# A change to a kernel

A Trainium2 kernel in Tile. Each change is traced through the code before it is run; then its result is given, and at the end why.

## The inputs

From the reference program:

~~~python
D_MODEL = 1024
BATCH = 1
SEQ = 256
DEPTH = 1
POOL_WINDOWS = (2, 4, 8, 16)
POOL_GROUPS = len(POOL_WINDOWS)
POOL_WIDTH = D_MODEL // 2
POOL_GROUP_DIM = POOL_WIDTH // POOL_GROUPS
ATTN_HEADS = 8
HEAD_DIM = 64
ATTN_WIDTH = ATTN_HEADS * HEAD_DIM
MOBA_BLOCK = 256
MOBA_TOPK = 3
MOBA_Q_CHUNK = 64
ROPE_THETA = 500000.0
ROT_DIM = HEAD_DIM // 4
N_BRANCHES = 2
IN_PROJ_WIDTH = POOL_WIDTH + 3 * ATTN_WIDTH + N_BRANCHES * D_MODEL
PEER_HEADS = 8
PEER_NKEYS = 128
PEER_EXPERTS = PEER_NKEYS * PEER_NKEYS
PEER_QDIM = 256
PEER_HALF = PEER_QDIM // 2
PEER_TOPK = 16
PEER_TOKEN_CHUNK = 128
EPS = 1e-6
NEG = -1e30
CHUNK = 64
N_HEADS_A = 8
N_HEADS_B = 8
D_A = N_HEADS_A * HEAD_DIM
D_B = N_HEADS_B * HEAD_DIM
D_MIX = D_A + D_B
N_LEFT_CHUNKS = 8
BAND_CHUNKS = N_LEFT_CHUNKS + 1
REL_CLIP = 128
Q_BLOCK = 128
D_FF = 2816
CONV_WIDTH = 3
LN_EPS = 1e-5
DEEPNORM_ALPHA = (2.0 * DEPTH) ** 0.25
DEEPNORM_BETA = (8.0 * DEPTH) ** -0.25
PROJ_COLS = 3 * D_A + N_HEADS_A + 3 * D_B
def setup_inputs(seed=0):
    out = dict(first_inputs(seed))
    for name, value in second_inputs(seed + 1).items():
        if name != "x":
            out[name + "_2"] = value
    return out
def setup_inputs(seed=0):
    import zlib
    import numpy as np
    out = dict(_drawn_inputs(seed))
    spreads = {}
    factors = {'b_ada': 4.549,
     'norm_mix_g': 8.0,
     'pool_scale': 3.049,
     'norm_ffn_g': 18.483,
     'norm_final_g': 2.731,
     'b_forget_2': 37.784,
     'rel_bias_2': 3.541,
     'ln1_b_2': 2.828,
     'conv_b_2': 6.493,
     'ln2_b_2': 2.839}
    for name, (base, spread) in spreads.items():
        noise = np.random.default_rng([zlib.crc32(name.encode()), seed]).standard_normal(out[name].shape)
        drawn = base * np.exp(spread * noise) if base else spread * noise
        out[name] = __import__('jax').numpy.asarray(drawn.astype(out[name].dtype))
    for name, factor in factors.items():
        out[name] = (out[name] * factor).astype(out[name].dtype)
    return out
~~~

## The kernel

This version passes the check below. Parts that the changes do not touch are left out, as marked.

~~~python
from contextlib import ExitStack
import concourse.bass as bass
import concourse.tile as tile
from concourse import mybir
from concourse._compat import with_exitstack
F32 = mybir.dt.float32
F32R = mybir.dt.float32r
I32 = mybir.dt.int32
U32 = mybir.dt.uint32
AF = mybir.ActivationFunctionType
OP = mybir.AluOpType
AX = mybir.AxisListType
T, D = 256, 1024
KC = D // 128
NKEY = 128
NH, K = 8, 16
BIG = 1e30
EPS = 1e-6
LN_EPS = 1e-5
ALPHA = 2.0 ** 0.25
D_FF = 2816
FC = D_FF // 128
class Weights:
    def __init__(self, nc, pool, blocks, raw_ahead, split_ahead):
        self.nc, self.pool, self.blocks = nc, pool, blocks
        self.raw_ahead, self.split_ahead = raw_ahead, split_ahead
        self.raw, self.parts, self.ring, self.n_raw, self.n_split = {}, {}, set(), 0, 0
        self.elsewhere = set()
        self.limit, self.queue = len(blocks), nc.sync
    def _tile(self, i, tag, dt, bufs):
        a, b = self.blocks[i][1]
        t = self.pool.tile([128, 1056], dt, tag=tag, name=tag, bufs=bufs)
        return t[:, :a * b].rearrange("p (a b) -> p a b", a=a)
    def _split(self, i):
        raw = self.raw[i]
        if not self.blocks[i][2]:
            self.parts[i] = raw
            return
        hi = self._tile(i, "hi", F32R, self.split_ahead)
        lo = self._tile(i, "lo", F32R, self.split_ahead)
        self.nc.scalar.copy(hi, raw)
        self.nc.vector.tensor_tensor(lo, raw, hi.bitcast(F32), op=OP.subtract)
        self.parts[i] = (hi, lo)
        self.ring.discard(i)
    def place(self, i, t):
        a, b = self.blocks[i][1]
        self.raw[i] = t[:, :a * b].rearrange("p (a b) -> p a b", a=a)
        self.queue.dma_start(self.raw[i], self.blocks[i][0])
    def prefetch(self, upto=None):
        upto = min(len(self.blocks) if upto is None else upto, self.limit)
        while self.n_raw < upto and (self.n_raw in self.elsewhere or len(self.ring) < self.raw_ahead):
            i = self.n_raw
            if i not in self.elsewhere:
                self.raw[i] = self._tile(i, "raw", F32, self.raw_ahead)
                self.queue.dma_start(self.raw[i], self.blocks[i][0])
                self.ring.add(i)
            self.n_raw += 1
    def ensure(self, first, upto):
        self.ring = {i for i in self.ring if i >= first}
        self.prefetch()
        while self.n_split < min(upto, self.n_raw):
            self._split(self.n_split)
            self.n_split += 1
            self.prefetch()
    def get(self, i, ahead=None):
        self.ensure(i, i + (ahead or self.split_ahead))
        return self.parts.pop(i)
class Steps:
    def __init__(self, *gens):
        self.gens = list(gens)
    def run(self, n=1):
        for _ in range(n):
            while self.gens:
                try:
                    next(self.gens[0])
                    break
                except StopIteration:
                    self.gens.pop(0)
    def drain(self):
        while self.gens:
            self.run()
@with_exitstack
def fused_blocks_kernel(ctx: ExitStack, tc: tile.TileContext, a, out: bass.AP):
    nc = tc.nc
    ctx.enter_context(tc.manual_schedule())
    const = ctx.enter_context(tc.tile_pool(name="const", bufs=1))
    big = ctx.enter_context(tc.tile_pool(name="big", bufs=1))
    wpool = ctx.enter_context(tc.tile_pool(name="wpool", bufs=1))
    ps = ctx.enter_context(tc.tile_pool(name="ps", bufs=1, space=bass.MemoryType.PSUM))
    def slot(tag, name, dt=F32):
        return big.tile([128, 2064 if tag in "CD" else 2048], dt, tag=tag, name=name)[:, 0:2048]
    def slot3(tag, name, a_, dt=F32):
        return slot(tag, name, dt).rearrange("p (a b) -> p a b", a=a_)
    mm_pool = []
    def open_mm():
        mm_es = ExitStack()
        mm_pool[:] = [mm_es, mm_es.enter_context(tc.tile_pool(name="mm", bufs=2, space=bass.MemoryType.PSUM))]
    def close_mm():
        mm_pool[0].close()
    def mm_tile():
        return mm_pool[1].tile([128, 512], F32, tag="mm", name="mm")
    def aux_tile(name="aux"):
        return ps.tile([128, 512], F32, tag="aux", name=name, bufs=2)
    def mm3(o, lh, ll, rh, rl, first, last):
        nc.tensor.matmul(o, lh, rh, start=first, stop=False)
        nc.tensor.matmul(o, lh, rl, start=False, stop=False)
        nc.tensor.matmul(o, ll, rh, start=False, stop=last)
    def keep_clock(o, x, n):
        for _ in range(n):
            nc.tensor.matmul(o, x[:, 0, 0:128], x[:, 0:2, :], start=True, stop=True)
    def split(hi, lo, src):
        nc.scalar.copy(hi, src)
        nc.vector.tensor_tensor(lo, src, hi.bitcast(F32), op=OP.subtract)
    blocks, W = [], {}
    def block(src, shape, do_split=True):
        blocks.append((src, shape, do_split))
        return len(blocks) - 1
    def cols(key, w, c0, n):
        src = w[:, c0:c0 + n].rearrange("(k p) f -> p k f", p=128)
        W[key] = [block(src[:, k:k + 4], (4, n)) for k in range(0, w.shape[0] // 128, 4)]
    def add_dot(n):
        W["dot", n] = block(a["w_ada_t"][n * 128:(n + 1) * 128].rearrange("p (o f) -> p o f", o=1), (1, 1024), False)
    def add_ada(g, kc, half):
        c0 = g * 2048 + half * 1024
        W["ada", g, kc, half] = block(a["w_ada"][0][kc * 128:(kc + 1) * 128, c0:c0 + 1024]
                                      .rearrange("p (o f) -> p o f", o=2), (2, 512), False)
    def in_block(j, g):
        src = a["w_in"][0][g * 512:(g + 1) * 512, j * 256:(j + 1) * 256].rearrange("(k p) f -> p k f", p=128)
        W.setdefault(("in", j), []).append(block(src, (4, 256)))
    FIRST, ADA_STEPS = (2, 3, 4, 5, 6, 7), (2, 2)
    for g in range(2):
        for kc in range(4 * g, 4 * g + 4):
            add_dot(8 + kc)
            add_dot(kc)
        for j in FIRST:
            in_block(j, g)
    later = [(g, kc, half) for g in (1, 2) for kc in range(KC) for half in range(2)]
    for j in (0, 1, 8, 9, 10, 11, 12, 13, 14, 15):
        for g in range(2):
            in_block(j, g)
            for _ in range(min(ADA_STEPS[g], len(later))):
                add_ada(*later.pop(0))
    for j in range(4):
# ... lines 144 to 150 left out
    for c0 in in2_order:
# ... lines 152 to 164 left out
    ws = Weights(nc, wpool, blocks, 7, 6)
    wq_blocks = [i for j in range(8) for i in W["wq", j]]
    WQ_SLOTS = {"G": 4, "K": 14, "J": 6, "I": 2}
    IN_SLOTS = {'A': [(0, 0), (0, 1)]}
    ws.elsewhere = {wq_blocks[first + n] for first in WQ_SLOTS.values() for n in range(2)}
    ws.elsewhere |= {W["in", j][g] for slot_blocks in IN_SLOTS.values() for j, g in slot_blocks}
    def place(tag):
        first = WQ_SLOTS[tag]
        t = slot3(tag, "wq" + tag, 2)
        for n in range(2):
            ws.place(wq_blocks[first + n], t[:, n])
    side, ada_side = [Steps()], [Steps()]
    def ends(outs, i, kc, n):
        return kc == 0 and i == 0, kc == n - 1 and i == len(outs) - 1
    def token_major(key, acts, outs, steps=(1, 1), shared=True, evac=None):
        n = len(W[key]) * 4
        for g, i in enumerate(W[key]):
# ... lines 182 to 191 left out
            side[0].run(steps[g])
    def feature_major(key, acts, outs, steps=(1, 1), evac=None):
        n = len(W[key]) * 4
        for g, i in enumerate(W[key]):
            w = ws.get(i)
            for f, o in enumerate(outs):
                fs = slice(f * 128, (f + 1) * 128)
                for k in range(4):
                    kc = 4 * g + k
                    h, l = acts(kc)
                    mm3(o, w[0][:, k, fs], w[1][:, k, fs], h, l, *ends(outs, f, kc, n))
            if evac and i == W[key][-1]:
                evac()
            ada_side[0].run(ADA_STEPS[g])
            side[0].run(steps[g])
    def parts(hi, lo):
        return lambda kc: (hi[:, kc, :], lo[:, kc, :])
    def halves(o):
        return [o[:, 0:256], o[:, 256:512]]
    def pair3(o):
        return o.rearrange("p (c t) -> p c t", c=2)
    c_col = const.tile([128, 2, KC], F32, name="c_col")
    nc.sync.dma_start(c_col[:, 0], a["c_t"])
    ada_buf = slot3("A", "ada_buf", 2)
    c_all, ada_out = ada_buf[:, 0], ada_buf[:, 1]
    nc.sync.dma_start(c_all, a["c"].to_broadcast([128, D]))
    xT = slot3("B", "xT", KC)
    nc.sync.dma_start(xT, a["x_t"])
    vcol = const.tile([128, 76], F32, name="vcol")
    nc.sync.dma_start(vcol, a["cols1"])
    ws.prefetch(6)
    ident = const.tile([128, 128], F32, name="ident")
    nc.scalar.dma_start(ident, a["ident"])
    es = ExitStack()
    tmp = es.enter_context(tc.tile_pool(name="tmp1", bufs=2))
    pp = es.enter_context(tc.tile_pool(name="pp1", bufs=1, space=bass.MemoryType.PSUM))
    open_mm()
    ones = const.tile([128, 128], F32, name="ones")
    nc.vector.memset(ones, 1.0)
    eps_t = const.tile([128, 2], F32, name="eps_t")
    nc.vector.memset(eps_t[:, 0:1], EPS)
    nc.vector.memset(eps_t[:, 1:2], LN_EPS)
    nc.scalar.activation(ada_out, c_all, AF.Sigmoid)
    nc.vector.tensor_tensor(c_all, c_all, ada_out, op=OP.mult)
    nc.scalar.activation(c_col[:, 1], c_col[:, 0], AF.Sigmoid)
    G_MIX, P_SCALE, G_FFN, G_FIN = 48, 56, 60, 68
    modc = const.tile([128, 48], F32, name="modc")
    def square_sums(o, sq, dcs):
        for dc in dcs:
            for t in range(2):
                nc.tensor.matmul(o[:, t:t + 1], sq[:, dc, t * 128:(t + 1) * 128], ones[:, 0:1],
                                 start=dc == 0 and t == 0, stop=dc == KC - 1 and t == 1)
    def rstd_rows(o, rstd):
        nc.scalar.activation(rstd, o[:, 0:2], AF.Sqrt, bias=eps_t[:, 0:1], scale=1.0 / D)
        nc.vector.reciprocal(rstd, rstd)
        rows = o[:, 128:384]
        for t in range(2):
            nc.tensor.matmul(rows[:, t * 128:(t + 1) * 128], rstd[:, t:t + 1].to_broadcast([128, 128]), ident,
                             start=t == 0, stop=t == 1)
        return rows
    def softmax(tmp, neg):
        mn = tmp.tile([128, 2], F32, tag="mn", name="mn")
        sm = tmp.tile([128, 2], F32, tag="sm", name="sm")
        p = tmp.tile([128, 384], F32, tag="p", name="p", bufs=3)
# ... lines 256 to 265 left out
    def attention(pp, tmp, qT, kT, v, logits, y_hi, y_lo, heads=range(8), y_bufs=1):
        p, pts, yp = {}, {}, {}
        for i in range(8 + 3):
            if 0 <= i - 2 < 8:
                h = heads[i - 2]
                pt = pp.tile([128, 512], F32, tag="s", name="pt", bufs=2)[:, 0:384]
                for n in range(3):
                    nc.tensor.transpose(pt[:, n * 128:(n + 1) * 128], p[h][:, n * 128:(n + 1) * 128], ident)
                pts[h] = tmp.tile([128, 384], F32, tag="pts", name="pts")
                nc.scalar.copy(pts[h], pt)
            if 0 <= i - 3 < 8:
                h = heads[i - 3]
                c, b = h // 2, 64 * (h % 2)
                if b == 0:
                    yp[c] = pp.tile([128, 256], F32, tag="y", name="yp", bufs=y_bufs)
# ... lines 281 to 287 left out
            if i < 8:
                h = heads[i]
                c, b = h // 2, 64 * (h % 2)
                sc = pp.tile([128, 512], F32, tag="s", name="sc", bufs=2)[:, 0:384]
                q, k = qT[b:b + 64, c, :], kT[b:b + 64, c, :]
                for n, (o, qs, ks) in enumerate(((sc[:, 0:128], q[:, 0:128], k[:, 0:128]),
                                                 (sc[:, 128:384], q[:, 128:256], k))):
                    nc.tensor.matmul(o, qs, ks, start=True, stop=logits.add is None)
                    if logits.add:
                        logits.add(h, o, n)
                neg = tmp.tile([128, 384], F32, tag="neg", name="neg")
                logits.finish(h, neg, sc)
                p[h] = softmax(tmp, neg)
            yield
    sq = slot3("E", "sq", KC)
    rstd = const.tile([128, 2], F32, name="rstd")
    nc.scalar.activation(sq, xT, AF.Square)
    xn = slot3("F", "xn", KC)
    def mod_dot(n):
        w = ws.get(W["dot", n], 1)
        nc.vector.scalar_tensor_tensor(ada_out, w[:, 0], 1.0, c_all, op0=OP.mult, op1=OP.mult, accum_out=modc[:, n:n + 1])
    mod_row = {}
    def modulation():
        for g in (1, 2):
            mp = pp.tile([128, 512], F32, tag="o", name="mp")
            for kc in range(KC):
                for half in range(2):
                    w = ws.get(W["ada", g, kc, half])
                    for n in range(2):
                        j = 2 * half + n
                        nc.tensor.matmul(mp[32 * j:32 * j + 32, :], c_rep[:, kc, :], w[:, n, :],
                                         start=kc == 0, stop=kc == KC - 1, tile_position=(0, 32 * j))
                    if (kc, half) == (KC - 1, 1):
                        mod_row[g] = tmp.tile([128, 512], F32, tag="modrow", name="modrow", bufs=1)
# ... lines 322 to 325 left out
    def mod_columns(g):
        mt = aux_tile("mt")
        for b in range(4):
            nc.tensor.transpose(mt[:, b * 128:(b + 1) * 128], mod_row[g][:, b * 128:(b + 1) * 128], ident)
        v = mt.rearrange("p (b j r) -> p j b r", b=4, j=4)[:, :, :, 0]
        s = slice(16 * g, 16 * g + 16)
        nc.vector.tensor_tensor(modc[:, s].rearrange("p (j b) -> p j b", j=4), v,
                                vcol[:, s].rearrange("p (j b) -> p j b", j=4), op=OP.add)
    A1 = const.tile([128, KC], F32, name="A1")
    def subtract(lo, full, hi):
        nc.vector.tensor_tensor(lo, full, hi.bitcast(F32), op=OP.subtract)
    def affine_split(his, los, fulls, srcs, scales, biases, between=None):
        last = None
        for hi, lo, f, src, scale, bias in zip(his, los, fulls, srcs, scales, biases):
            nc.scalar.activation(hi, src, AF.Identity, bias=bias, scale=scale)
            nc.vector.tensor_scalar(f, src, scale, bias, op0=OP.mult, op1=OP.add)
            if last:
                subtract(*last)
            last = (lo, f, hi)
            if between:
                next(between, None)
        subtract(*last)
    def blocks_of(t):
        return [t[:, kc, :] for kc in range(KC)]
    def columns(t, c0=0):
        return [t[:, c0 + kc:c0 + kc + 1] for kc in range(KC)]
    hh, hl = slot3("C", "hh", KC, F32R), slot3("D", "hl", KC, F32R)
    full = (tmp.tile([128, 256], F32, tag="mtmp", name="mtmp", bufs=2) for _ in range(KC))
    qk = slot3("G", "qk", 8)
    qT, kT = qk[:, 0:4, :], qk[:, 4:8, :]
    uv = slot3("H", "uv", 4)
    utok, vtok = uv[:, 0:2, :], uv[:, 2:4, :]
    h_parts = parts(hh, hl)
    first_ps = [mm_tile(), mm_tile()] + [pp.tile([128, 512], F32, tag=tag, name="first_ps", bufs=bufs)
                                         for tag, bufs in (("o", 1), ("y", 1), ("s", 2), ("s", 2))]
    raws, turned = slot3("E", "qk_raw", 4), slot3("F", "qk_turned", 4)
    def turn(n):
        for i, k in ((0, 8), (8, 0)):
            dst, src = (t[:, n:n + 2].rearrange("(b p) j f -> b p j f", b=2) for t in (turned, raws))
            eng = (nc.gpsimd, nc.scalar)[i // 8]
            for b in range(2):
                eng.dma_start(dst[b, i:i + 8], src[b, k:k + 8])
    def rope(n):
        t, dst = pair3(turned[:, n]), qk[:, 2 * n:2 * n + 2, :]
        nc.vector.tensor_tensor(t, t, cs[:, 1:2, :].to_broadcast([128, 2, 256]), op=OP.mult)
        nc.vector.tensor_tensor(dst, pair3(raws[:, n]), cs[:, 0:1, :].to_broadcast([128, 2, 256]), op=OP.mult)
        nc.vector.tensor_tensor(dst, dst, t, op=OP.add)
    for g in range(2):
        ks = slice(4 * g, 4 * g + 4)
        for kc in range(4 * g, 4 * g + 4):
            mod_dot(8 + kc)
            mod_dot(kc)
            if kc == 2:
                sq_ps = aux_tile()
                square_sums(sq_ps, sq, range(KC))
                rs = rstd_rows(sq_ps, rstd)
            if kc in (3, 4):
                nc.vector.tensor_tensor(xn[:, ks], xT[:, ks], rs[:, None, :].to_broadcast([128, 4, 256]), op=OP.mult)
        for c0 in (4 * g, 8 + 4 * g):
            nc.vector.tensor_tensor(modc[:, c0:c0 + 4], modc[:, c0:c0 + 4], vcol[:, c0:c0 + 4], op=OP.add)
        nc.vector.scalar_tensor_tensor(A1[:, ks], modc[:, 8 + 4 * g:12 + 4 * g], 1.0,
                                       vcol[:, G_MIX + 4 * g:G_MIX + 4 * g + 4], op0=OP.add, op1=OP.mult)
        if g == 1:
            for tag, slot_blocks in IN_SLOTS.items():
                t = slot3(tag, "w_in" + tag, 2)
                for n, (j, half) in enumerate(slot_blocks):
                    ws.place(W["in", j][half], t[:, n])
        affine_split(blocks_of(hh)[ks], blocks_of(hl)[ks], full, blocks_of(xn)[ks], columns(A1)[ks], columns(modc)[ks],
                     (ws.ensure(W["in", FIRST[0]][g], W["in", FIRST[0]][g] + n) for n in (0, 0, 1, 1)))
        if g == 0:
            rope_c = slot("J", "rope_c")
            cs = rope_c[:, 0:512].rearrange("p (a b) -> p a b", a=2)
            nc.scalar.dma_start(cs, a["rope"])
        if g == 1:
            nc.gpsimd.memset(turned, 0.0)
            nc.vector.tensor_tensor(c_col[:, 0], c_col[:, 0], c_col[:, 1], op=OP.mult)
            c_rep = tmp.tile([128, KC, 32], F32, name="c_rep", bufs=1)
            nc.vector.tensor_copy(c_rep, c_col[:, 0, :, None].to_broadcast([128, KC, 32]))
        for j, o in zip(FIRST, first_ps):
            w = ws.get(W["in", j][g])
            for i, oi in enumerate(halves(o)):
                for k in range(4):
                    kc = 4 * g + k
                    h, l = h_parts(kc)
                    if j < 6:
                        fs = slice(i * 128, (i + 1) * 128)
                        mm3(oi, w[0][:, k, fs], w[1][:, k, fs], h, l, *ends(halves(o), i, kc, KC))
                    else:
                        ts = slice(i * 128, (i + 1) * 128)
                        mm3(oi, h[:, ts], l[:, ts], w[0][:, k, :], w[1][:, k, :], *ends(halves(o), i, kc, KC))
            if g == 0 and j == FIRST[-1]:
                keep_clock(aux_tile(), hh, 14)
            if g == 1:
                if j in (5, 7):
                    for n in range(2):
                        rope(j - 5 + n)
                if j < 6:
                    nc.scalar.activation(raws[:, j - 2], o, AF.Copy, scale=-0.125 if j < 4 else 1.0)
                    if j in (3, 5):
                        turn(j - 3)
                else:
                    nc.scalar.copy(vtok[:, :, (j - 6) * 256:(j - 5) * 256], pair3(o))
    cmask = const.tile([128, 384], F32, name="cmask")
    nc.sync.dma_start(cmask, a["cmask"])
    pool_c = slot("K", "pool_c")
    band, pw = (pool_c[:, c].rearrange("p (g f) -> p g f", g=4) for c in (slice(0, 1536), slice(1536, 2048)))
    nc.sync.dma_start(band, a["band"])
    nc.sync.dma_start(pw, a["pool_w"][0].rearrange("g i o -> i g o"))
    keyT = slot3("L", "keyT", 16)
    nc.sync.dma_start(keyT, a["keys_t"])
    ada_side[0] = Steps(modulation())
    def token_block(j, dst):
        o = mm_tile()
        token_major(("in", j), h_parts, halves(o))
        c0 = (j % 2) * 256
        nc.scalar.copy(dst[:, :, c0:c0 + 256], pair3(o))
    class CausalLogits:
        add = None
        @staticmethod
        def finish(h, neg, sc):
            nc.vector.tensor_tensor(neg, sc, cmask, op=OP.add)
    def two_parts(tag, name):
        t = slot3(tag, name, 8, F32R)
        return t[:, 0:4, :], t[:, 4:8, :]
    yh, yl = two_parts("I", "y_moba")
    poh, pol = two_parts("J", "y_pool")
    def pool_steps():
        df = {}
        for i in range(5):
            if i > 0:
# ... lines 456 to 458 left out
                m = tmp.tile([128, 256], F32, tag="pm", name="pm")
                nc.scalar.activation(m, o[:, :256], AF.Copy, scale=vcol[:, P_SCALE + g:P_SCALE + g + 1])
                split(poh[:, g, :], pol[:, g, :], m)
            if i < 4:
# ... lines 463 to 466 left out
                df[i] = tmp.tile([128, 256], F32, tag="df", name="df")
# ... lines 468 to 476 left out
        def evac():
            if j == 11:
                nc.scalar.activation(gate[0][:, 0:6], gate[0][:, 0:6], AF.Sigmoid)
            nc.scalar.activation(gate[b][:, fc:fc + 2, :], pair3(o), AF.Copy if j < 11 else AF.Sigmoid)
        feature_major(("in", j), h_parts, halves(o), evac=evac)
    side[0].drain()
    warm = const.tile([128, 1], F32, name="warm")
    nc.scalar.activation(warm, eps_t[:, 0:1], AF.Sqrt)
    mh, ml = slot3("H", "mh", KC, F32R), slot3("A", "ml", KC, F32R)
    for j in range(4):
        m = []
        for n, (key, y) in enumerate((("bp", parts(poh, pol)), ("ba", parts(yh, yl)))):
            o = mm_tile()
            feature_major((key, j), y, halves(o))
            t = tmp.tile([128, 2, 256], F32, tag=("rtmp", "qraw")[n], name=f"m{n}")
# ... lines 492 to 498 left out
    A2 = const.tile([128, KC], F32, name="A2")
# ... lines 500 to 502 left out
    xah, xal = (big.tile([128, KC, 258], F32R, tag=tag, name=name) for tag, name in (("C", "xah"), ("D", "xal")))
    for n in range(2):
        split(xah[:, :, 256 + n], xal[:, :, 256 + n], shift2)
    sq_ps = aux_tile("sq_ps2")
# ... lines 507 to 513 left out
        for dc in (2 * j, 2 * j + 1):
# ... lines 515 to 517 left out
        for dc in (2 * j, 2 * j + 1):
# ... lines 519 to 522 left out
    rs = const.tile([128, 256], F32, name="rs")
# ... lines 524 to 527 left out
    pp = es.enter_context(tc.tile_pool(name="pp2", bufs=1, space=bass.MemoryType.PSUM))
    open_mm()
    kp = es.enter_context(tc.tile_pool(name="kp", bufs=2))
    iota16 = const.tile([128, 16], F32, name="iota16")
    nc.gpsimd.iota(iota16, pattern=[[1, 16]], base=0, channel_multiplier=0, allow_small_or_imprecise_dtypes=True)
    scores, experts, gsm = {}, {}, {}
    def queries(h):
        first = W["wq", h][0]
        w = [ws.get(first, 2), ws.get(first + 1, 1)]
        qv = kp.tile([128, 512], F32, tag="qv", name="qv", bufs=1)
        cq = kp.tile([128, 2], F32, tag="cq", name="cq")
        def product(f, o, kcs):
            for kc in kcs:
                wh, wl = (p[:, kc % 4, f * 128:(f + 1) * 128] for p in w[kc // 4])
                mm3(o, wh, wl, xah[:, kc, :], xal[:, kc, :], kc == 0, kc == KC - 1)
            if kc == KC - 1:
                nc.scalar.copy(cq[:, f:f + 1], o[:, 256:257])
        def shifted(f, o):
            q = qv[:, f * 256:(f + 1) * 256]
            nc.vector.tensor_tensor(q, o[:, 0:256], rs, op=OP.mult)
            nc.scalar.activation(q, q, AF.Identity, bias=cq[:, f:f + 1])
# ... lines 549 to 567 left out
        scores[h] = kp.tile([128, 4, 128], F32, tag="scores", name="scores", bufs=8)
# ... lines 569 to 573 left out
    def eight(lists, k0):
        for vals, idx, src in lists:
            nc.vector.max(vals[:, k0:k0 + 8], src)
        for vals, idx, src in lists:
            nc.vector.max_index(idx[:, k0:k0 + 8], vals[:, k0:k0 + 8], src)
    def replace(lists):
        for vals, idx, src in lists:
            nc.vector.match_replace(src, vals[:, 0:8], src, -3e38)
    def topk(t, h):
        s = scores["first" if (t, h) == (0, 0) else h][:, 2 * t:2 * t + 2]
        sv = kp.tile([128, 2, K], F32, tag="sv", name="sv")
        si = kp.tile([128, 2, K], U32, tag="si", name="si")
        cv = kp.tile([128, K], F32, tag="cv", name="cv")
        ci = kp.tile([128, K], U32, tag="ci", name="ci")
        lists = [(sv[:, i], si[:, i], s[:, i]) for i in range(2)]
        first = (t, h) == (0, 0)
        cand = kp.tile([128, K, K], F32, tag="cand", name="cand", bufs=1)
        flat = cand.rearrange("p a b -> p (a b)")
        sif = kp.tile([128, 2, K], F32, tag="sif", name="sif")
        def candidates(n):
            c = flat[:, 0:n * n].rearrange("p (a b) -> p a b", a=n)
            nc.vector.tensor_tensor(c, sv[:, 0, 0:n, None].to_broadcast([128, n, n]),
                                    sv[:, 1, None, 0:n].to_broadcast([128, n, n]), op=OP.add)
            nc.vector.tensor_copy(sif[:, :, 0:n], si[:, :, 0:n])
        rc = kp.tile([128, 2, K], U32, tag="rc", name="rc", bufs=1)
        rcf = kp.tile([128, 2, K], F32, tag="rcf", name="rcf", bufs=1)
        sel = kp.tile([128, 2, K], F32, tag="sel", name="sel")
        ex = kp.tile([128, K], I32, tag="ex", name="ex", bufs=3)
        experts[t, h] = ex
        def select(k0, n, bits=4):
# ... lines 604 to 609 left out
            eq = kp.tile([128, 2, n, K], F32, tag="eq", name="eq", bufs=1)[:, :, :, 0:m]
# ... lines 611 to 643 left out
        ng = kp.tile([128, 1], F32, tag="ng", name="ng")
        nc.vector.tensor_single_scalar(ng, cv[:, 0:1], -1.0, op=OP.mult)
        g = kp.tile([128, K], F32, tag="g", name="g", bufs=3)
        sm = kp.tile([128, 1], F32, tag="gs", name="gs")
        nc.scalar.activation(g, cv, AF.Exp, bias=ng, accum_out=sm)
# ... lines 649 to 652 left out
        yield
    def token_rows(o, src, t, c0, n):
        for i in range(n):
            nc.tensor.transpose(o[:, i * 128:(i + 1) * 128], src[:, c0 + i, t * 128:(t + 1) * 128], ident)
    tags = {"u": ["E", "H", "I"], "v": ["A", "G", "J"]}
    tables = {"u": a["peer_u"][0], "v": a["peer_v"][0]}
    counts, rows = {"u": 0, "v": 0}, {}
    def gather(kind, unit, k):
        if k % 2 == 0:
            rows[kind] = slot3(tags[kind][counts[kind] % 3], kind + "rows", 2)
            counts[kind] += 1
        g = rows[kind][:, k % 2, :]
        nc.gpsimd.indirect_dma_start(out=g, out_offset=None, in_=tables[kind],
                                     in_offset=bass.IndirectOffsetOnAxis(ap=experts[unit][:, k:k + 1], axis=0))
        return g
    st = const.tile([128, 4], F32, name="st")
# ... lines 669 to 695 left out
    ws.limit = first_in2 + 2
# ... lines 697 to 705 left out
        ks = slice(4 * g, 4 * g + 4)
        nc.gpsimd.tensor_tensor(h2T[:, ks], xT[:, ks], rs[:, None, :].to_broadcast([128, 4, 256]), op=OP.mult)
    for kc in range(KC):
        nc.scalar.activation(h2T[:, kc, :], h2T[:, kc, :], AF.Identity, bias=shift2[:, kc:kc + 1], scale=A2[:, kc:kc + 1])
    h2rows = pp.tile([128, 1024], F32, tag="h2", name="h2rows")
# ... lines 711 to 715 left out
    dot = kp.tile([128, 1024], F32, tag="dot", name="dot", bufs=1)
    more_queries = Steps(*(queries(h) for h in range(1, NH)))
    units = [(t, h) for t in range(2) for h in range(NH)]
    HK = K // 2
# ... lines 720 to 722 left out
    for n, run in enumerate(runs + [None]):
        prev = runs[n - 1] if n else None
        if run:
            unit, half = run
            after = units[n // 2 + 1] if n // 2 + 1 < len(units) else None
            if half == 0:
                act = kp.tile([128, K], F32, tag="act", name="act")
                if after and n:
                    next_topk = Steps(topk(*after))
            if n == 14:
                ws.ensure(first_in2, first_in2 + 2)
                close_mm()
                pp_rows = es.enter_context(tc.tile_pool(name="pp_rows", bufs=1, space=bass.MemoryType.PSUM))
                h2rows_1 = pp_rows.tile([128, 1024], F32, name="h2rows_1")
# ... lines 737 to 750 left out
        if prev and prev[0][1] == 0 and prev[1] == 0:
            acc = pp.tile([128, 1024], F32, tag=("acc", "h2")[prev[0][0]], name="acc")
        for k in range(HK):
# ... lines 754 to 767 left out
            if prev:
                dg = kp.tile([128, 128], F32, tag="dg", name="dg", bufs=3)
# ... lines 770 to 778 left out
        if run:
            if half == 1:
                next_topk.drain()
            w = kp.tile([128, HK], F32, tag="wgt", name="wgt")
# ... lines 783 to 794 left out
    vb_ps = pp.tile([128, 1024], F32, tag="acc", name="vb_ps")
# ... lines 796 to 798 left out
    def band_values(t):
        ts = slice(t * 128, (t + 1) * 128)
        for n in range(2):
            o = vb_ps[:, n * 512 + t * 256:n * 512 + (t + 1) * 256]
            for kc in range(KC):
                (h, l), (wh, wl) = x_parts(kc), (p[:, kc % 4, :] for p in vb_w[n][kc // 4])
                mm3(o, h[:, ts], l[:, ts], wh, wl, kc == 0 and t == 0, kc == KC - 1 and t == 1)
# ... lines 806 to 815 left out
    pp = es.enter_context(tc.tile_pool(name="pp3", bufs=1, space=bass.MemoryType.PSUM))
    open_mm()
    fp = es.enter_context(tc.tile_pool(name="fp", bufs=2))
    biases = [slot(tag, "bias")[:, :1536].rearrange("p (h s) -> p h s", h=4) for tag in "AF"]
# ... lines 820 to 823 left out
    tri = fp.tile([128, 128], F32, name="tri", bufs=1)
    nc.sync.dma_start(tri, a["tri"])
    bfg = fp.tile([128, 8], F32, name="bfg", bufs=1)
    nc.sync.dma_start(bfg, a["b_forget_2"].to_broadcast([128, 8]))
    col2 = const.tile([128, 192], F32, name="col2")
# ... lines 829 to 835 left out
    ftok = fp.tile([128, 2, 8], F32, name="ftok", bufs=1)
    lf = fp.tile([128, 2, 8], F32, name="lf", bufs=1)
    ncum = fp.tile([128, 2, 8], F32, name="ncum", bufs=1)
    def features2(c0, dst, scale, steps=(0, 0)):
        o = mm_tile()
        feature_major(("in2", c0), x_parts, halves(o), steps,
                      evac=lambda: nc.scalar.activation(dst, pair3(o), AF.Copy, scale=scale))
    def tokens2(c0, dst, steps=(0, 0)):
        o = mm_tile()
        token_major(("in2", c0), x_parts, halves(o), steps, evac=lambda: nc.scalar.copy(dst, pair3(o)))
    class FoxLogits:
        @staticmethod
        def add(h, o, i):
            l0 = lf[:, 0, h:h + 1].to_broadcast([128, 128])
            if i == 0:
                nc.tensor.matmul(o, l0, tri, start=False, stop=True)
            else:
                l1 = lf[:, 1, h:h + 1].to_broadcast([128, 128])
                nc.tensor.matmul(o[:, 0:128], l0, tri, start=False, stop=False)
                nc.tensor.matmul(o[:, 128:256], l0, ones, start=False, stop=False)
                nc.tensor.matmul(o[:, 128:256], l1, tri, start=False, stop=True)
        @staticmethod
        def finish(h, neg, sc):
            for i, s in enumerate((slice(0, 128), slice(128, 384))):
                nc.vector.scalar_tensor_tensor(neg[:, s], sc[:, s], ncum[:, i, h:h + 1], cmask[:, s],
                                               op0=OP.add, op1=OP.add)
    class BandLogits:
        add = None
        @staticmethod
        def finish(h, neg, sc):
            nc.vector.tensor_tensor(neg, sc, biases[h // 4][:, h % 4], op=OP.subtract)
# ... lines 867 to 875 left out
    def evac():
        for t in range(2):
            nc.vector.tensor_tensor(ftok[:, t], os_[t][:, 256:264], bfg, op=OP.add)
            nc.scalar.copy(va[:, t, 256:512], os_[t][:, 0:256])
    token_major(("in2", 1280), x_parts, [o[:, 0:264] for o in os_], (1, 1), shared=False, evac=evac)
    sp_ = fp.tile([128, 2, 8], F32, name="sp_", bufs=1)
    nc.vector.scalar_tensor_tensor(sp_, ftok, -1.0, ftok, op0=OP.mult, op1=OP.max)
    nc.scalar.activation(sp_, sp_, AF.Exp, scale=-1.0)
    nc.scalar.activation(sp_, sp_, AF.Ln, bias=1.0)
    nc.vector.scalar_tensor_tensor(lf, ftok, 0.0, sp_, op0=OP.min, op1=OP.subtract)
    def cum_steps():
        o = aux_tile()
        nc.tensor.matmul(o[:, 0:8], tri, lf[:, 0], start=True, stop=True)
        nc.tensor.matmul(o[:, 8:16], ones, lf[:, 0], start=True, stop=False)
        nc.tensor.matmul(o[:, 8:16], tri, lf[:, 1], start=False, stop=True)
        nc.scalar.activation(ncum, o[:, 0:16].rearrange("p (t h) -> p t h", t=2), AF.Copy, scale=-1.0)
        yield
# ... lines 893 to 902 left out
    def out2(g, j, t, w, y, order):
        ts = slice(t * 128, (t + 1) * 128)
        for k in order:
            h, l = y(k)
            mm3(mixed[t][j // 2][:, (j % 2) * 256:(j % 2 + 1) * 256], h[:, ts], l[:, ts], w[0][:, k, :], w[1][:, k, :],
                g == 1 and j % 2 == 0 and k == 0, g == 0 and j % 2 == 1 and k == 1)
# ... lines 909 to 914 left out
    def row_stats(fp, bs):
        mv = fp.tile([128, 4], F32, tag="mv", name="mv")
        nc.vector.bn_aggr(mv[:, 0:2], bs.rearrange("p a b -> p (a b)"))
        nc.scalar.activation(mv[:, 2:3], mv[:, 1:2], AF.Sqrt, bias=eps_t[:, 1:2])
        return mv
# ... lines 920 to 922 left out
    bs = fp.tile([128, 2, 2, 6], F32, name="bs", bufs=1)
    nc.scalar.activation(warm, eps_t[:, 0:1], AF.Sqrt)
    col_halves = [slice(n * 512, (n + 1) * 512) for n in range(2)]
    def residual(r, x, o, t, n, bs):
        s = col_halves[n]
        nc.vector.scalar_tensor_tensor(r[:, t, s], x[:, t, s], ALPHA, o, op0=OP.mult, op1=OP.add)
        nc.vector.bn_stats(bs[:, t, n], r[:, t, s])
    def to_features(t, n, o):
        ts = slice(t * 128, (t + 1) * 128)
        for k in range(4):
            nc.tensor.transpose(o[:, k * 128:(k + 1) * 128], xm[:, t, (4 * n + k) * 128:(4 * n + k + 1) * 128], ident)
        return lambda: split(xh2[:, 4 * n:4 * n + 4, ts], xl2[:, 4 * n:4 * n + 4, ts], o.rearrange("p (k t) -> p k t", k=4))
    def layer_norm(dst, r, t, mv, gb, n, between=None):
        s = col_halves[n]
        nc.vector.scalar_tensor_tensor(dst[:, t, s], r[:, t, s], mv[:, 0:1], gb[:, 0, s], op0=OP.subtract, op1=OP.mult)
        if between:
            between()
        if n == 0:
            nc.vector.reciprocal(mv[:, 2:3], mv[:, 2:3])
        nc.vector.scalar_tensor_tensor(dst[:, t, s], dst[:, t, s], mv[:, 2:3], gb[:, 1, s], op0=OP.mult, op1=OP.add)
    def norm_columns(mv):
        nc.vector.reciprocal(mv[:, 2:3], mv[:, 2:3])
        nc.vector.scalar_tensor_tensor(mv[:, 3:4], mv[:, 0:1], -1.0, mv[:, 2:3], op0=OP.mult, op1=OP.mult)
    def layer_norm_gpsimd(dst, r, t, mv, gb, n):
        s = col_halves[n]
        nc.scalar.activation(dst[:, t, s], r[:, t, s], AF.Identity, bias=mv[:, 3:4], scale=mv[:, 2:3])
        nc.gpsimd.tensor_tensor(dst[:, t, s], dst[:, t, s], gb[:, 0, s], op=OP.mult)
        nc.gpsimd.tensor_tensor(dst[:, t, s], dst[:, t, s], gb[:, 1, s], op=OP.add)
    def layer_norm_vector(dst, r, t, mv, gb, n):
        s = col_halves[n]
        nc.vector.scalar_tensor_tensor(dst[:, t, s], r[:, t, s], mv[:, 0:1], gb[:, 0, s], op0=OP.subtract, op1=OP.mult)
        nc.vector.scalar_tensor_tensor(dst[:, t, s], dst[:, t, s], mv[:, 2:3], gb[:, 1, s], op0=OP.mult, op1=OP.add)
# ... lines 955 to 967 left out
    for j in range(4):
# ... lines 969 to 971 left out
        if j > 1:
            finish_split = to_features(0, j - 2, pp.tile([128, 512], F32, tag="s", name="x0T", bufs=2))
            if j == 2:
                finish_split()
    keep_clock(pp.tile([128, 512], F32, tag="y", name="unread", bufs=2), yah, 14)
# ... lines 977 to 986 left out
    pp = es.enter_context(tc.tile_pool(name="pp4", bufs=1, space=bass.MemoryType.PSUM))
    open_mm()
    fp = es.enter_context(tc.tile_pool(name="fp4", bufs=2))
    down = [[pp.tile([128, 512], F32, tag=f"down{t}{n}", name=f"down{t}{n}") for n in range(2)] for t in range(2)]
    def conv(o, c, tag):
        u = fp.tile([128, 2, 256], F32, tag=tag, name=tag)
        for f in range(2):
            src, dst = o[:, f * 256:(f + 1) * 256], u[:, f, :]
            nc.scalar.activation(dst, src, AF.Identity, bias=ccol[:, 3, c + f:c + f + 1],
                                 scale=ccol[:, 2, c + f:c + f + 1])
            for n in (1, 2):
                nc.vector.scalar_tensor_tensor(dst[:, n:], src[:, :256 - n], ccol[:, 2 - n, c + f:c + f + 1],
                                               dst[:, n:], op0=OP.mult, op1=OP.add)
        return u
# ... lines 1001 to 1003 left out
    bs = fp.tile([128, 2, 2, 6], F32, name="bs", bufs=1)
    y = {}
    def down_proj(kc, w, tiles=(0, 1), column_halves=(0, 1)):
        yh_, yl_ = y[kc // 2]
        for t in tiles:
            ts = slice((kc % 2) * 256 + t * 128, (kc % 2) * 256 + (t + 1) * 128)
            for n in column_halves:
                ns = slice(n * 512, (n + 1) * 512)
                mm3(down[t][n], yh_[:, ts], yl_[:, ts], w[0][:, 0, ns], w[1][:, 0, ns], kc == 0, kc == FC - 1)
    for j in range(FC // 2 + 1):
# ... lines 1014 to 1041 left out
        if j < FC // 2:
            nc.scalar.activation(us[1], us[1], AF.Gelu_apprx_tanh)
            nc.vector.tensor_tensor(us[0], us[0], us[1], op=OP.mult)
            y[j] = [fp.tile([128, 512], F32R, tag=n, name=n) for n in ("yh", "yl")]
# ... lines 1046 to 1048 left out
_NAMES = ["c", "w_ada", "w_in", "pool_w", "w_branch_pool", "w_branch_attn", "w_out", "peer_wq", "peer_u", "peer_v", "w_in_2", "b_forget_2", "w_out_2", "ln1_g_2", "ln1_b_2", "w_up_2",
# ... lines 1050 to 1052 left out
    half = 8
    inv = np.float32(500000.0) ** (-np.arange(half, dtype=np.float32) / np.float32(half))
    ang = np.arange(T, dtype=np.float32)[:, None] * inv[None, :].astype(np.float32)
    rope = np.zeros((128, 2, T), np.float32)
# ... lines 1057 to 1068 left out
        full = np.zeros((T, T), np.float32)
# ... lines 1070 to 1077 left out
def kernel(**inputs):
# ... lines 1079 to 1099 left out
    aps = {n: nc.dram_tensor(f"in_{n}_dram", v.shape, _mybir.dt.from_np(v.dtype), kind="ExternalInput").ap()
           for n, v in arrays.items()}
    o = nc.dram_tensor("out_0_dram", (1, T, D), _mybir.dt.from_np(np.dtype("float32")), kind="ExternalOutput").ap()
# ... lines 1103 to 1107 left out
~~~

## The check

Each version is built for the chip and then run in the instruction-level simulator with its race detector on. The run must end, and the outputs must be finite and agree with the reference within bounds. A version can fail by a data race, a semaphore race, a deadlock, NaN or inf, wrong values, a read of memory that it has not written, or a refusal by the build. The simulator fills memory that was never written with NaN and refuses most reads of bytes that still belong to an earlier tile. Tile gives a tile its slot at its first write; tiles of one tag take their slots in the order in which the code first writes them, while other ready work may be reordered; a deadlock over slots is found when the kernel is built.

## Change 1, to the kernel above

~~~diff
--- before.py
+++ after.py
@@ -39,7 +39,8 @@
         hi = self._tile(i, "hi", F32R, self.split_ahead)
         lo = self._tile(i, "lo", F32R, self.split_ahead)
         self.nc.scalar.copy(hi, raw)
-        self.nc.vector.tensor_tensor(lo, raw, hi.bitcast(F32), op=OP.subtract)
+        eng = self.nc.gpsimd if self.blocks[i][2] == "pool" else self.nc.vector
+        eng.tensor_tensor(lo, raw, hi.bitcast(F32), op=OP.subtract)
         self.parts[i] = (hi, lo)
         self.ring.discard(i)
     def place(self, i, t):
@@ -127,13 +128,16 @@
     def in_block(j, g):
         src = a["w_in"][0][g * 512:(g + 1) * 512, j * 256:(j + 1) * 256].rearrange("(k p) f -> p k f", p=128)
         W.setdefault(("in", j), []).append(block(src, (4, 256)))
-    FIRST, ADA_STEPS = (2, 3, 4, 5, 6, 7), (2, 2)
-    for g in range(2):
-        for kc in range(4 * g, 4 * g + 4):
+    ADA_STEPS = (2, 2)
+    FIRST_GROUPS = ((0, 1), (2, 3), (4, 5), (6,), (7,))
+    for group in FIRST_GROUPS:
+        for kc in group:
             add_dot(8 + kc)
             add_dot(kc)
-        for j in FIRST:
-            in_block(j, g)
+        for kc in group:
+            rows = a["w_in"][0][kc * 128:(kc + 1) * 128]
+            W["first", kc] = [block(rows[:, 512:1536].rearrange("p (f c) -> p f c", f=8), (8, 128)),
+                              block(rows[:, 1536:2048].rearrange("p (o c) -> p o c", o=1), (1, 512), "pool")]
     later = [(g, kc, half) for g in (1, 2) for kc in range(KC) for half in range(2)]
     for j in (0, 1, 8, 9, 10, 11, 12, 13, 14, 15):
         for g in range(2):
@@ -210,16 +214,17 @@
         return [o[:, 0:256], o[:, 256:512]]
     def pair3(o):
         return o.rearrange("p (c t) -> p c t", c=2)
-    c_col = const.tile([128, 2, KC], F32, name="c_col")
-    nc.sync.dma_start(c_col[:, 0], a["c_t"])
     ada_buf = slot3("A", "ada_buf", 2)
     c_all, ada_out = ada_buf[:, 0], ada_buf[:, 1]
-    nc.sync.dma_start(c_all, a["c"].to_broadcast([128, D]))
+    nc.scalar.dma_start(c_all, a["c"].to_broadcast([128, D]))
+    ws.prefetch(2)
     xT = slot3("B", "xT", KC)
     nc.sync.dma_start(xT, a["x_t"])
     vcol = const.tile([128, 76], F32, name="vcol")
     nc.sync.dma_start(vcol, a["cols1"])
     ws.prefetch(6)
+    c_col = const.tile([128, 2, KC], F32, name="c_col")
+    nc.scalar.dma_start(c_col[:, 0], a["c_t"])
     ident = const.tile([128, 128], F32, name="ident")
     nc.scalar.dma_start(ident, a["ident"])
     es = ExitStack()
@@ -301,8 +306,12 @@
             yield
     sq = slot3("E", "sq", KC)
     rstd = const.tile([128, 2], F32, name="rstd")
-    nc.scalar.activation(sq, xT, AF.Square)
-    xn = slot3("F", "xn", KC)
+    warm_up = aux_tile("warm_up")
+    for _ in range(18):
+        nc.tensor.matmul(warm_up[:, 0:128], ones, ones, start=True, stop=True)
+    for half in (slice(0, 4), slice(4, 8)):
+        nc.scalar.activation(sq[:, half], xT[:, half], AF.Square)
+    xn = slot3("K", "xn", KC)
     def mod_dot(n):
         w = ws.get(W["dot", n], 1)
         nc.vector.scalar_tensor_tensor(ada_out, w[:, 0], 1.0, c_all, op0=OP.mult, op1=OP.mult, accum_out=modc[:, n:n + 1])
@@ -334,23 +343,7 @@
     A1 = const.tile([128, KC], F32, name="A1")
     def subtract(lo, full, hi):
         nc.vector.tensor_tensor(lo, full, hi.bitcast(F32), op=OP.subtract)
-    def affine_split(his, los, fulls, srcs, scales, biases, between=None):
-        last = None
-        for hi, lo, f, src, scale, bias in zip(his, los, fulls, srcs, scales, biases):
-            nc.scalar.activation(hi, src, AF.Identity, bias=bias, scale=scale)
-            nc.vector.tensor_scalar(f, src, scale, bias, op0=OP.mult, op1=OP.add)
-            if last:
-                subtract(*last)
-            last = (lo, f, hi)
-            if between:
-                next(between, None)
-        subtract(*last)
-    def blocks_of(t):
-        return [t[:, kc, :] for kc in range(KC)]
-    def columns(t, c0=0):
-        return [t[:, c0 + kc:c0 + kc + 1] for kc in range(KC)]
     hh, hl = slot3("C", "hh", KC, F32R), slot3("D", "hl", KC, F32R)
-    full = (tmp.tile([128, 256], F32, tag="mtmp", name="mtmp", bufs=2) for _ in range(KC))
     qk = slot3("G", "qk", 8)
     qT, kT = qk[:, 0:4, :], qk[:, 4:8, :]
     uv = slot3("H", "uv", 4)
@@ -370,61 +363,66 @@
         nc.vector.tensor_tensor(t, t, cs[:, 1:2, :].to_broadcast([128, 2, 256]), op=OP.mult)
         nc.vector.tensor_tensor(dst, pair3(raws[:, n]), cs[:, 0:1, :].to_broadcast([128, 2, 256]), op=OP.mult)
         nc.vector.tensor_tensor(dst, dst, t, op=OP.add)
-    for g in range(2):
-        ks = slice(4 * g, 4 * g + 4)
-        for kc in range(4 * g, 4 * g + 4):
+    def modulated(kc):
+        full = tmp.tile([128, 256], F32, tag="mtmp", name="mtmp", bufs=2)
+        scale, bias = A1[:, kc:kc + 1], modc[:, kc:kc + 1]
+        nc.scalar.activation(hh[:, kc], xn[:, kc], AF.Identity, bias=bias, scale=scale)
+        nc.scalar.activation(full, xn[:, kc], AF.Identity, bias=bias, scale=scale)
+        subtract(hl[:, kc], full, hh[:, kc])
+    def evacuate(j):
+        if j < 6:
+            nc.scalar.activation(raws[:, j - 2], first_ps[j - 2], AF.Copy, scale=-0.125 if j < 4 else 1.0)
+            if j in (3, 5):
+                turn(j - 3)
+        else:
+            nc.scalar.copy(vtok[:, j - 6, :], first_ps[j - 2])
+    n_first = W["first", KC - 1][1] + 1
+    for group in FIRST_GROUPS:
+        ks = slice(group[0], group[-1] + 1)
+        for kc in group:
             mod_dot(8 + kc)
             mod_dot(kc)
-            if kc == 2:
-                sq_ps = aux_tile()
-                square_sums(sq_ps, sq, range(KC))
-                rs = rstd_rows(sq_ps, rstd)
-            if kc in (3, 4):
-                nc.vector.tensor_tensor(xn[:, ks], xT[:, ks], rs[:, None, :].to_broadcast([128, 4, 256]), op=OP.mult)
-        for c0 in (4 * g, 8 + 4 * g):
-            nc.vector.tensor_tensor(modc[:, c0:c0 + 4], modc[:, c0:c0 + 4], vcol[:, c0:c0 + 4], op=OP.add)
-        nc.vector.scalar_tensor_tensor(A1[:, ks], modc[:, 8 + 4 * g:12 + 4 * g], 1.0,
-                                       vcol[:, G_MIX + 4 * g:G_MIX + 4 * g + 4], op0=OP.add, op1=OP.mult)
-        if g == 1:
-            for tag, slot_blocks in IN_SLOTS.items():
-                t = slot3(tag, "w_in" + tag, 2)
-                for n, (j, half) in enumerate(slot_blocks):
-                    ws.place(W["in", j][half], t[:, n])
-        affine_split(blocks_of(hh)[ks], blocks_of(hl)[ks], full, blocks_of(xn)[ks], columns(A1)[ks], columns(modc)[ks],
-                     (ws.ensure(W["in", FIRST[0]][g], W["in", FIRST[0]][g] + n) for n in (0, 0, 1, 1)))
-        if g == 0:
+        if group[0] == 0:
+            sums = aux_tile("sums")[:, 0:256]
+            for dc in range(KC):
+                nc.tensor.matmul(sums, ones, sq[:, dc, :], start=dc == 0, stop=dc == KC - 1)
+            rs = sq[:, 0, :]
+            nc.scalar.activation(rs, sums, AF.Sqrt, bias=eps_t[:, 0:1], scale=1.0 / D)
+            nc.vector.reciprocal(rs, rs)
+        nc.gpsimd.tensor_tensor(xn[:, ks], xT[:, ks], rs[:, None, :].to_broadcast([128, len(group), 256]), op=OP.mult)
+        both = modc[:, 0:16].rearrange("p (a k) -> p a k", a=2)[:, :, ks]
+        nc.vector.tensor_tensor(both, both, vcol[:, 0:16].rearrange("p (a k) -> p a k", a=2)[:, :, ks], op=OP.add)
+        nc.vector.scalar_tensor_tensor(A1[:, ks], modc[:, 8 + ks.start:8 + ks.stop], 1.0,
+                                       vcol[:, G_MIX + ks.start:G_MIX + ks.stop], op0=OP.add, op1=OP.mult)
+        for kc in group:
+            modulated(kc)
+        for kc in group:
+            first, last = kc == 0, kc == KC - 1
+            w = [ws.get(i, min(4, n_first - i)) for i in W["first", kc]]
+            for f in range(8):
+                mm3(halves(first_ps[f // 2])[f % 2], w[0][0][:, f], w[0][1][:, f], hh[:, kc, :], hl[:, kc, :],
+                    first and f % 2 == 0, last and f % 2 == 1)
+                if last and f % 2:
+                    evacuate(2 + f // 2)
+            for t in range(2):
+                ts = slice(t * 128, (t + 1) * 128)
+                mm3(first_ps[4 + t], hh[:, kc, ts], hl[:, kc, ts], w[1][0][:, 0], w[1][1][:, 0], first, last)
+                if last:
+                    evacuate(6 + t)
+        if group[0] == 0:
             rope_c = slot("J", "rope_c")
             cs = rope_c[:, 0:512].rearrange("p (a b) -> p a b", a=2)
             nc.scalar.dma_start(cs, a["rope"])
-        if g == 1:
             nc.gpsimd.memset(turned, 0.0)
             nc.vector.tensor_tensor(c_col[:, 0], c_col[:, 0], c_col[:, 1], op=OP.mult)
             c_rep = tmp.tile([128, KC, 32], F32, name="c_rep", bufs=1)
             nc.vector.tensor_copy(c_rep, c_col[:, 0, :, None].to_broadcast([128, KC, 32]))
-        for j, o in zip(FIRST, first_ps):
-            w = ws.get(W["in", j][g])
-            for i, oi in enumerate(halves(o)):
-                for k in range(4):
-                    kc = 4 * g + k
-                    h, l = h_parts(kc)
-                    if j < 6:
-                        fs = slice(i * 128, (i + 1) * 128)
-                        mm3(oi, w[0][:, k, fs], w[1][:, k, fs], h, l, *ends(halves(o), i, kc, KC))
-                    else:
-                        ts = slice(i * 128, (i + 1) * 128)
-                        mm3(oi, h[:, ts], l[:, ts], w[0][:, k, :], w[1][:, k, :], *ends(halves(o), i, kc, KC))
-            if g == 0 and j == FIRST[-1]:
-                keep_clock(aux_tile(), hh, 14)
-            if g == 1:
-                if j in (5, 7):
-                    for n in range(2):
-                        rope(j - 5 + n)
-                if j < 6:
-                    nc.scalar.activation(raws[:, j - 2], o, AF.Copy, scale=-0.125 if j < 4 else 1.0)
-                    if j in (3, 5):
-                        turn(j - 3)
-                else:
-                    nc.scalar.copy(vtok[:, :, (j - 6) * 256:(j - 5) * 256], pair3(o))
+    for tag, slot_blocks in IN_SLOTS.items():
+        t = slot3(tag, "w_in" + tag, 2)
+        for n, (j, half) in enumerate(slot_blocks):
+            ws.place(W["in", j][half], t[:, n])
+    for n in range(4):
+        rope(n)
     cmask = const.tile([128, 384], F32, name="cmask")
     nc.sync.dma_start(cmask, a["cmask"])
     pool_c = slot("K", "pool_c")
~~~

### Trace

1. The diff, hunk by hunk.
   - `_split`: `lo` is subtracted on gpsimd when the block flag is `"pool"`.
   - Block list: groups (0,1),(2,3),(4,5),(6,),(7,). Each row chunk kc has two dots, one (8,128) block and one (1,512) block.
   - Start: `c_all` and `c_col` load from the scalar queue, and `ws.prefetch(2)` comes before xT.
   - `warm_up` makes 18 matmuls into an aux bank, `sq` is made in halves, and `xn` moves from tag F to K.
   - `affine_split`, `blocks_of`, `columns` and `full` go; `modulated` and `evacuate` arrive.
   - The main loop runs per group, `rs` lives in `sq[:, 0, :]`, and the placement in A and the ropes follow the loop.

2. Block numbers. Group (0,1) has dots 0-3 and weights 4,5 and 6,7. The next has dots 8-11 and weights 12-15; then dots 16-19 and weights 20-23; dots 24,25 and weights 26,27; dots 28,29 and weights 30,31. `n_first` is 32. The first `in_block(0, 0)` is 32, ada blocks are 33 and 34, and `in_block(0, 1)` is 35; so `elsewhere` holds 32 and 35 here. Dot order, 8+kc then kc, matches the calls of `mod_dot`.

3. Can a block be split before `place` has given it `raw`? `get(i, min(4, n_first - i))` gives upto 8 for i=4, 9 for 5, 10 for 6, 11 for 7. For i=26 it is 30, for 27 it is 31, for 30 and 31 it is 32. `mod_dot` asks for one block. `n_split` stops at 32, so `self.raw[32]` is not touched before `ws.place`. Closed by the `min`.

4. Can the raw ring of 7 lock? First trip: `get(4, 4)` splits 4 to 7, each discard admits one load, and the ring becomes 8 to 14. `get(5, 4)` counts dot 8 as split but leaves it in the ring until a later `ensure` drops it. Late trip: `get(27, 4)` reaches block 30 while dots 28 and 29 are unread. The ring is 28,29,30,31,33,34,36; discarding 30 admits 37, whose DMA needs one free slot. Block 30's copy and subtraction are already emitted and wait on nothing after 37, so a slot comes free from 30. Tile takes slots from a free pool, so 28 need not be first out. The `in`/`ada` sequence has the same shape: a look-ahead of six splits an `in` block past unread ada blocks. No cycle is found here.

5. Can the hi/lo rings of 6 lock? At most four weight blocks are split and unread (4 to 7). When 12 to 15 are split, all matmuls of kc 0 and 1 have been emitted. At block 30 only 26, 27 and 30 are live. Six slots suffice.

6. Are the new shapes right? `_tile` makes 1056 columns; 8*128=1024 and 1*512 fit. Columns 512 to 1536 are old j=2..5; chunk f goes to `halves(first_ps[f // 2])[f % 2]`, the old (j, i). Columns 1536 to 2048 are j=6,7; `first_ps[4 + t]` now holds one token half by 512 columns, and `vtok[:, j - 6, :]` with j=6+t is [128,512] from `uv` as [128,4,512]. The layout agrees with what the old copy produced.

7. Do accumulation groups clear each other? For f=0, kc=0 the first matmul has start set and clears the bank's bits. f=1 has start False, finds clear bits and overwrites; the Trainium skill (PSUM) states that a `first_mm` clears the whole bank over the written quadrants and that a matmul without it overwrites clear bits. Later kc add. The f odd, kc=7 matmul stops, and evacuation comes after both halves. The value banks have one region of 512 fp32, exactly one bank, started at kc=0 and stopped at kc=7. The six banks are two mm, o, y and two s; aux has its own two.

8. Is `rs` right and alive? `ones` as stationary gives each partition the sum over partitions of `sq[:, dc]`, added over eight dc: the sum of squares per token. Sqrt with scale 1/D and EPS, then reciprocal, gives [128,256]. It overwrites `sq[:, 0]` after the matmul read it; `sums` itself depends on that read. `raws` shares tag E, and its first write is `evacuate(2)` in kc=7, emitted after the last gpsimd read of `rs` for group (7,). The release therefore precedes the new tile without a cycle. `ones` is memset before `warm_up` and `sums`.

9. Slots K, F, J, A. `xn` in K is last read by `modulated(7)`; `pool_c` is first written after the loop. `turned` is now the first tile in F, so its memset in group 0 waits on nobody; the DMAs of `turn` write it later, tracked by Tile. `rope_c` in J is loaded before any `rope`. `ada_buf` in A ends with `mod_dot(7)`, and `place` writes A afterwards. Sync-queue loads ahead of `place` need only the raw slots of blocks up to 31, all consumed before it. No ordering gap appears.

10. Modulation columns. `both` adds vcol to columns ks and 8+ks once per group, since the groups are disjoint. A1 uses modc 8+ks and vcol 48+ks. `hh` and `full` use the same scale and bias on the same engine, and `hl` is their difference. `full` has two buffers, each released by its subtract.

11. Is gpsimd legal for the new work? `xn` reads xT, `rs` in SBUF and writes SBUF; with `rs` formerly in PSUM this would be refused, but `rs` is now `sq[:, 0, :]`. The pool split reads raw and hi in SBUF and writes lo in SBUF as F32R. The Trainium skill (GPSIMD) forbids PSUM only; it does not say whether an F32R output from this engine is treated as vector's is. It is a 4-byte output and the subtraction is elementwise, so a small doubt remains. Its Q7 cores each read their own partitions, so that page's warning about stale reads across cores does not bite; Tile orders the remaining engines.

12. Removed names. `affine_split`, `blocks_of`, `columns` and `FIRST` have no use in the printed later lines; unprinted lines are not judged. `square_sums` and `rstd_rows` remain. `c_col` is declared before its Sigmoid, and both scalar-queue loads precede their readers.

13. Weighing. No certain fault was found. The riskiest access is `raws` taking slot E from `rs`, closed by `evacuate` standing after the final `xn` multiplication; next is the look-ahead at block 32, closed by `min(4, n_first - i)`. The leftover doubts are the F32R write from gpsimd and unprinted uses of removed names. The forecast is a pass.

Verdict before the run: it passes the check (chance of passing: 83 in 100).

### Result

The version passed the check. It also gave the right result on a Trainium2 chip.

## Why change 1 passed

A near version deadlocked:

~~~text
DeadlockException: Deadlock detected!
Tile qk_turned_145 (needed by I-268, InstMemset from kernel.py::416) is waiting for a slot of tag 'F' of pool 'big' (bufs=1); all of that tag's slots are held by xn_132.
Tile raw_299 (needed by I-300, InstDMACopy from kernel.py::56) is waiting for a slot of tag 'raw' (without tag= or offset=, a tile's tag is its name) of pool 'wpool' (bufs=7); all of that tag's slots are held by raw_192, raw_198, raw_204, raw_273, raw_276, raw_279, raw_293.
If the tiles on a line above must be live at the same time, raise bufs= for their tag or give some of them another tag.
  line 1101, in kernel: with _tile.TileContext(nc) as tc:
~~~

From that version to this one:

~~~diff
--- before.py
+++ after.py
@@ -312,5 +312,5 @@
     for half in (slice(0, 4), slice(4, 8)):
         nc.scalar.activation(sq[:, half], xT[:, half], AF.Square)
-    xn = slot3("F", "xn", KC)
+    xn = slot3("K", "xn", KC)
     def mod_dot(n):
         w = ws.get(W["dot", n], 1)
~~~

The riskiest access is `nc.gpsimd.memset(turned, 0.0)`, now in group 0. `turned` has tag F in pool `big`, which has `bufs=1`. The line that keeps it right is `xn = slot3("K", "xn", KC)`: F is then free at the memset. K's next printed tile, `pool_c`, comes after the loop, when `modulated(7)` has read the last of `xn`.

The near version differs only in `slot3("F", "xn", KC)`. Its message says `qk_turned_145`, needed by memset I-268, waits for tag F, held by `xn_132`. That slot returns only after `modulated(7)`. In the code, the later groups' `xn` multiplications are `nc.gpsimd.tensor_tensor`, written after the memset on the same engine, and `tc.manual_schedule()` makes each engine issue its instructions in the order written. They wait behind the memset while it waits for them. The stalled `raw_299` line is likely a consequence: the next weight split stands behind `modulated(2)` and `modulated(3)` on scalar and vector, these wait for the stalled `xn` multiplication, and unconsumed blocks keep all seven raw slots. The message does not name that link.

The kernel before change 1 also had both tiles in F. There the memset stood under `if g == 1`, after `affine_split` had issued the last reads of `xn`, and the `xn` multiplications ran on vector.

The trace in hindsight. The forecast was right. Step 9 decided it: "`turned` is now the first tile in F, so its memset in group 0 waits on nobody" is the condition the near version broke. The block numbers, look-ahead ends and ring contents of steps 2 to 4 recount as written. Step 13 ranked slot E and block 32 above slot F; the near run shows F was the tighter place, and step 9 did not name the gpsimd cycle behind it. The result settles two doubts: the F32R write from gpsimd is accepted and correct, on the chip too, and unprinted uses of removed names do not break the build.

To carry over. When a write that first claims a single-slot tag moves earlier on an engine whose order `tc.manual_schedule()` fixes, check that the slot's previous holder needs no later instruction of that same engine before it is released.
